# Ordering of the second layer's differential-attention combine against the attention transposes, in a kernel that splits those transposes between the Tensor and Vector engines

A Trainium2 kernel in raw Bass, reviewed for correctness before it was run.

## The reference

~~~python
import math
import jax, jax.numpy as jnp
from jax import lax
import numpy as np
D_MODEL = 2048
BATCH = 1
SEQ = 256
DEPTH = 2
HEAD_DIM = 128
N_MIX_HEADS = D_MODEL // HEAD_DIM
A_HEADS = 3 * N_MIX_HEADS // 4
A_WIDTH = A_HEADS * HEAD_DIM
B_GROUPS = N_MIX_HEADS - A_HEADS
B_GROUP_DIM = HEAD_DIM
B_WIDTH = B_GROUPS * B_GROUP_DIM
EVEN_IN_WIDTH = 3 * A_WIDTH + B_WIDTH
DILATED_CONFIGS = ((128, 1), (512, 4), (2048, 16))
C_HEADS = D_MODEL // (2 * HEAD_DIM)
C_QK_WIDTH = C_HEADS * 2 * HEAD_DIM
C_V_DIM = 2 * HEAD_DIM
ODD_IN_WIDTH = 2 * C_QK_WIDTH + C_HEADS * C_V_DIM
D_FF = 4 * D_MODEL
NUM_BUCKETS = 32
MAX_DISTANCE = 1024
BIAS_HEADS = A_HEADS + C_HEADS
Q_BLOCK = 128
NORM_EPS = 1e-6
NEG_INF = -1e30
N_EVEN = (DEPTH + 1) // 2
N_ODD = DEPTH // 2
kernel_name = "hybrid_dilated_fourier_diffattn_encoder"
def rmsnorm(x, g):
    xf = x.astype(jnp.float32)
    y = xf * lax.rsqrt(jnp.mean(xf * xf, axis=-1, keepdims=True) + NORM_EPS)
    return (y * g.astype(jnp.float32)).astype(x.dtype)
def t5_bucket(rel):
    half = NUM_BUCKETS // 2
    base = jnp.where(rel > 0, half, 0)
    n = jnp.abs(rel)
    max_exact = half // 2
    nf = jnp.maximum(n, 1).astype(jnp.float32)
    large = max_exact + (jnp.log(nf / max_exact) / math.log(MAX_DISTANCE / max_exact)
                         * (half - max_exact)).astype(jnp.int32)
    large = jnp.minimum(large, half - 1)
    return base + jnp.where(n < max_exact, n, large)
def dilated_branch(q, k, v, table_a, window, dil):
    B, S, H, Dh = q.shape
    half = window // (2 * dil)
    qb = half
    L = S // dil
    nb = -(-L // qb)
    Lp = nb * qb
    def to_cls(t):
        t = t.reshape(B, L, dil, H, Dh).transpose(0, 2, 1, 3, 4)
        return jnp.pad(t, ((0, 0), (0, 0), (0, Lp - L), (0, 0), (0, 0)))
    def band(t):
        tp = jnp.pad(t, ((0, 0), (0, 0), (qb, qb), (0, 0), (0, 0)))
        tp = tp.reshape(B, dil, nb + 2, qb, H, Dh)
        return jnp.concatenate([tp[:, :, :-2], tp[:, :, 1:-1], tp[:, :, 2:]], axis=3)
    qblk = to_cls(q).reshape(B, dil, nb, qb, H, Dh)
    kband = band(to_cls(k))
    vband = band(to_cls(v)).astype(jnp.float32)
    qi = jnp.arange(qb)
    kj = jnp.arange(3 * qb)
    rel = kj[None, :] - qb - qi[:, None]
    t_key = jnp.arange(nb)[:, None] * qb + kj[None, :] - qb
    key_ok = (t_key >= 0) & (t_key < L)
    mask = (jnp.abs(rel) <= half)[None] & key_ok[:, None, :]
    bias = table_a.astype(jnp.float32)[t5_bucket(rel * dil)].transpose(2, 0, 1)
    logits = jnp.einsum('bcnqhd,bcnkhd->bcnhqk', qblk, kband).astype(jnp.float32)
    logits = logits * (1.0 / math.sqrt(Dh)) + bias[None, None, None]
    logits = jnp.where(mask[None, None, :, None], logits, NEG_INF)
    m = jnp.max(logits, axis=-1, keepdims=True)
    p = jnp.exp(logits - m)
    den = jnp.sum(p, axis=-1)
    o = jnp.einsum('bcnhqk,bcnkhd->bcnqhd', p, vband)
    o = o / den.transpose(0, 1, 2, 4, 3)[..., None]
    lse = (m[..., 0] + jnp.log(den)).transpose(0, 1, 2, 4, 3)
    o = o.reshape(B, dil, Lp, H, Dh)[:, :, :L].transpose(0, 2, 1, 3, 4).reshape(B, S, H, Dh)
    lse = lse.reshape(B, dil, Lp, H)[:, :, :L].transpose(0, 2, 1, 3).reshape(B, S, H)
    return o, lse
def dilated_attention(q, k, v, table_a):
    outs, lses = [], []
    for window, dil in DILATED_CONFIGS:
        o, l = dilated_branch(q, k, v, table_a, window, dil)
        outs.append(o)
        lses.append(l)
    w = jax.nn.softmax(jnp.stack(lses, axis=0), axis=0)
    return jnp.sum(w[..., None] * jnp.stack(outs, axis=0), axis=0)
def fourier_mix(u, w_f):
    B, S, _ = u.shape
    g = u.reshape(B, S, B_GROUPS, B_GROUP_DIM).astype(jnp.float32)
    f = jnp.fft.fft2(g, axes=(1, 3), norm='ortho').real
    return jnp.einsum('bsgc,gce->bsge', f, w_f.astype(jnp.float32)).reshape(B, S, B_WIDTH)
def even_mixer(h, w_in, w_f, w_out, table):
    B, S, _ = h.shape
    proj = h @ w_in
    qa = proj[..., :A_WIDTH].reshape(B, S, A_HEADS, HEAD_DIM)
    ka = proj[..., A_WIDTH:2 * A_WIDTH].reshape(B, S, A_HEADS, HEAD_DIM)
    va = proj[..., 2 * A_WIDTH:3 * A_WIDTH].reshape(B, S, A_HEADS, HEAD_DIM)
    ub = proj[..., 3 * A_WIDTH:]
    oa = dilated_attention(qa, ka, va, table[:, :A_HEADS]).reshape(B, S, A_WIDTH)
    ob = fourier_mix(ub, w_f)
    return jnp.concatenate([oa, ob], axis=-1).astype(h.dtype) @ w_out
def diff_attention(h, w_qkv, w_out, lq1, lk1, lq2, lk2, subln_g, table, layer_idx):
    B, S, _ = h.shape
    lambda_init = 0.8 - 0.6 * math.exp(-0.3 * layer_idx)
    proj = h @ w_qkv
    q = proj[..., :C_QK_WIDTH].reshape(B, S, C_HEADS, 2, HEAD_DIM)
    k = proj[..., C_QK_WIDTH:2 * C_QK_WIDTH].reshape(B, S, C_HEADS, 2, HEAD_DIM)
    v = proj[..., 2 * C_QK_WIDTH:].reshape(B, S, C_HEADS, C_V_DIM).astype(jnp.float32)
    f32 = jnp.float32
    lam = (jnp.exp(jnp.sum(lq1.astype(f32) * lk1.astype(f32)))
           - jnp.exp(jnp.sum(lq2.astype(f32) * lk2.astype(f32))) + lambda_init)
    table_c = table[:, A_HEADS:].astype(f32)
    nqb = S // Q_BLOCK
    qblocks = jnp.moveaxis(q.reshape(B, nqb, Q_BLOCK, C_HEADS, 2, HEAD_DIM), 1, 0)
    kpos = jnp.arange(S)
    scale = 1.0 / math.sqrt(HEAD_DIM)
    def one_block(args):
        qb, i = args
        qpos = i * Q_BLOCK + jnp.arange(Q_BLOCK)
        rel = kpos[None, :] - qpos[:, None]
        bias = table_c[t5_bucket(rel)].transpose(2, 0, 1)
        logits = jnp.einsum('bqhcd,bkhcd->bhcqk', qb, k).astype(f32) * scale
        p = jax.nn.softmax(logits + bias[None, :, None], axis=-1)
        a = p[:, :, 0] - lam * p[:, :, 1]
        return jnp.einsum('bhqk,bkhe->bqhe', a, v)
    o = lax.map(one_block, (qblocks, jnp.arange(nqb)))
    o = jnp.moveaxis(o, 0, 1).reshape(B, S, C_HEADS, C_V_DIM)
    o = rmsnorm(o, subln_g) * (1.0 - lambda_init)
    return o.reshape(B, S, C_HEADS * C_V_DIM).astype(h.dtype) @ w_out
def sqrelu_mlp(h, w1, w2):
    return jnp.square(jax.nn.relu(h @ w1)) @ w2
def setup_inputs(seed: int = 0) -> dict:
    key = jax.random.key(seed)
    ks = jax.random.split(key, 20)
    f32 = jnp.float32
    nrm = lambda k, shape, s: jax.random.normal(k, shape, f32) * s
    return {
        'x': nrm(ks[0], (BATCH, SEQ, D_MODEL), 1.0),
        'norm_mix_g': 1.0 + nrm(ks[1], (DEPTH, D_MODEL), 0.02),
        'norm_ffn_g': 1.0 + nrm(ks[2], (DEPTH, D_MODEL), 0.02),
        'norm_final_g': 1.0 + nrm(ks[3], (D_MODEL,), 0.02),
        'rel_bias_table': nrm(ks[4], (NUM_BUCKETS, BIAS_HEADS), 0.3),
        'w_in_even': nrm(ks[5], (N_EVEN, D_MODEL, EVEN_IN_WIDTH), D_MODEL ** -0.5),
        'w_fnet': nrm(ks[6], (N_EVEN, B_GROUPS, B_GROUP_DIM, B_GROUP_DIM), B_GROUP_DIM ** -0.5),
        'w_out_even': nrm(ks[7], (N_EVEN, D_MODEL, D_MODEL), D_MODEL ** -0.5),
        'w_qkv_odd': nrm(ks[8], (N_ODD, D_MODEL, ODD_IN_WIDTH), D_MODEL ** -0.5),
        'lambda_q1': nrm(ks[9], (N_ODD, HEAD_DIM), 0.1),
        'lambda_k1': nrm(ks[10], (N_ODD, HEAD_DIM), 0.1),
        'lambda_q2': nrm(ks[11], (N_ODD, HEAD_DIM), 0.1),
        'lambda_k2': nrm(ks[12], (N_ODD, HEAD_DIM), 0.1),
        'subln_g': 1.0 + nrm(ks[13], (N_ODD, C_V_DIM), 0.02),
        'w_out_odd': nrm(ks[14], (N_ODD, D_MODEL, D_MODEL), D_MODEL ** -0.5),
        'w_ff1': nrm(ks[15], (DEPTH, D_MODEL, D_FF), D_MODEL ** -0.5),
        'w_ff2': nrm(ks[16], (DEPTH, D_FF, D_MODEL), 0.5 * D_FF ** -0.5),
    }
def reference(x, norm_mix_g, norm_ffn_g, norm_final_g, rel_bias_table, w_in_even, w_fnet,
              w_out_even, w_qkv_odd, lambda_q1, lambda_k1, lambda_q2, lambda_k2, subln_g,
              w_out_odd, w_ff1, w_ff2):
    for i in range(DEPTH):
        h = rmsnorm(x, norm_mix_g[i])
        j = i // 2
        if i % 2 == 0:
            x = x + even_mixer(h, w_in_even[j], w_fnet[j], w_out_even[j], rel_bias_table)
        else:
            x = x + diff_attention(h, w_qkv_odd[j], w_out_odd[j], lambda_q1[j], lambda_k1[j],
                                   lambda_q2[j], lambda_k2[j], subln_g[j], rel_bias_table, i)
        x = x + sqrelu_mlp(rmsnorm(x, norm_ffn_g[i]), w_ff1[i], w_ff2[i])
    return rmsnorm(x, norm_final_g)
_drawn_inputs = setup_inputs
def setup_inputs(seed=0):
    import zlib
    import numpy as np
    out = dict(_drawn_inputs(seed))
    spreads = {}
    factors = {'norm_mix_g': 3.287,
     'norm_ffn_g': 3.589,
     'norm_final_g': 8.68,
     'lambda_q1': 3.092,
     'subln_g': 35.814,
     'lambda_q2': 3.531}
    for name, (base, spread) in spreads.items():
        noise = np.random.default_rng([zlib.crc32(name.encode()), seed]).standard_normal(out[name].shape)
        drawn = base * np.exp(spread * noise) if base else spread * noise
        out[name] = __import__('jax').numpy.asarray(drawn.astype(out[name].dtype))
    for name, factor in factors.items():
        out[name] = (out[name] * factor).astype(out[name].dtype)
    return out
~~~

## The kernel before

This version deadlocked:

~~~text
DeadlockException: Deadlock detected!
simulate(): machine quiescent with 14 timeline(s) still parked — deadlock:
  core 0 I-12532: parked on SemWait { wait: SyncWait { sync_type: semaphore, id: 165, ant_name: Some("attn_ready"), wait_mode: sem_ge_imm, wait_value: Some(26), wait_reg: None }, receive_overhead_ns: 12 }
  core 0 I-17295: parked on SemWait { wait: SyncWait { sync_type: semaphore, id: 132, ant_name: Some("lo_ready"), wait_mode: sem_ge_reg, wait_value: None, wait_reg: Some("SP_tmp_124") }, receive_overhead_ns: 0 }
  core 0 I-1890: parked on SemWait { wait: SyncWait { sync_type: semaphore, id: 133, ant_name: Some("w_used"), wait_mode: sem_ge_imm, wait_value: Some(380), wait_reg: None }, receive_overhead_ns: 8 }
  core 0 I-1892: parked on DeviceAcquire { device: Engine { engine: Activation, component: WAIT_STAGE }, role: OTHER, parts: DeviceParts { mask: 65535, mode: 0 } }
  core 0 I-276: parked on SemWait { wait: SyncWait { sync_type: semaphore, id: 176, ant_name: Some("omean_ready"), wait_mode: sem_ge_reg, wait_value: None, wait_reg: Some("Pool_tmp_273") }, receive_overhead_ns: 35 }
  core 0 I-277: parked on DeviceAcquire { device: Engine { engine: Pool, component: WAIT_STAGE }, role: OTHER, parts: DeviceParts { mask: 65535, mode: 0 } }
  core 0 I-5512: parked on SemWait { wait: SyncWait { sync_type: semaphore, id: 168, ant_name: Some("pt_ready"), wait_mode: sem_ge_imm, wait_value: Some(12), wait_reg: None }, receive_overhead_ns: 7 }
[cut]
~~~

Parts that the change does not touch are left out, as marked.

~~~python
from contextlib import ExitStack
import math
import numpy as np
import concourse.bass as bass
from concourse import mybir
F32 = mybir.dt.float32
F32R = mybir.dt.float32r
ALU = mybir.AluOpType
ACT = mybir.ActivationFunctionType
AX_X = mybir.AxisListType.X
P = 128
D = 2048
SEQ = 256
KT = D // P
QT = SEQ // P
A_HEADS, GROUPS, C_HEADS = 12, 4, 8
HEADS = A_HEADS + C_HEADS
BUCKETS = 32
FF_CHUNKS = 4
EPS = 1e-6
SCALE = 1.0 / math.sqrt(P)
LAMBDA_INIT = 0.8 - 0.6 * math.exp(-0.3 * 1)
LINE = 2 * SEQ
QUAD = 32
QUADS = P // QUAD
HALF = KT // 2 * P
RAW_SLOTS = 4
RING = 4
WIDE = 4 * P
COL_GROUPS = D // WIDE
OPEN = 4
N0 = 2 * OPEN
OPEN_RING = RING * HALF // WIDE
CHUNKS = ((0, 1), (1, 2), (2, 3), (3, 4), (4, 5), (5, 6), (6, 8), (8, 10), (10, 12), (12, 14), (14, 16))
CHUNK_OF = {lo: c for c, (lo, hi) in enumerate(CHUNKS)}
WARM = 9
# ... lines 37 to 48 left out
UNITS = U_FF1 + 2 * KT * FF_CHUNKS
# ... lines 50 to 67 left out
G_LAST = G_FF1 + COL_GROUPS * (FF_CHUNKS - 1)
TILES = WIDE // P
UP_GROUPS = COL_GROUPS * FF_CHUNKS
# ... lines 71 to 78 left out
SQUARES = QT * COL_GROUPS
BIAS_FIRST = 4
Y_DVE = ((0, D // 2, D), (1, 6 * P, 11 * P), (1, 11 * P, D))
Y_ACT = ((0, 0, D // 2), (1, 0, 6 * P))
def trunk(nc, first_x, x_fm, x_tok, opening, weights, final_gain, subln, lambdas, positions, w_fnet,
          channel_dft, position_dft, identity, out):
    ctx = ExitStack()
    with ctx:
        def sb(name, shape, dt=F32):
            return ctx.enter_context(nc.sbuf_tensor(name, shape, dt))
        def pb(name, shape):
            return ctx.enter_context(nc.psum_tensor(name, shape, F32))
        def sem(name):
            return ctx.enter_context(nc.semaphore(name))
# ... lines 93 to 176 left out
        bias_line = nc.dram_tensor("bias_line", (HEADS, LINE), F32, kind="Internal").ap()
        attn_store = nc.dram_tensor("attn_store", (P, 2 * SEQ), F32, kind="Internal").ap()
# ... lines 179 to 202 left out
        qk_hi, qk_ready = sem("qk_hi"), sem("qk_ready")
        pt_ready, pt_copied, pt_split = sem("pt_ready"), sem("pt_copied"), sem("pt_split")
        attn_blocked, attn_stored, attn_turned = sem("attn_blocked"), sem("attn_stored"), sem("attn_turned")
        o_ready = sem("o_ready")
# ... lines 207 to 331 left out
        def _(act):
# ... lines 333 to 407 left out
            def copy_attn(n):
                def step():
# ... lines 410 to 415 left out
                    else:
                        act.wait_ge(pt_ready, tensor_turns(n) + 1)
                        act.activation(attn_t[:, 0, :, :], ps_attn_t[:, :, ::-1], ACT.Copy).then_inc(pt_copied, 1)
                return step
# ... lines 420 to 627 left out
        def _(dve):
# ... lines 629 to 742 left out
                        dve.scalar_tensor_tensor(v[:, 1, t, :], v_banks[layer][t], rstd_col[:, t:t + 1],
                                                 v[:, 0, t, :].bitcast(F32), ALU.mult, ALU.subtract
                                                 ).then_inc(v_split, 1)
                return step
            def score_rows(m, s, exps_before, head):
                def step():
                    dve.wait_ge(scores_ready, s + 1)
                    if exps_before:
                        dve.wait_ge(exp_done, exps_before)
                    if s and by_vector(s - 1):
                        dve.wait_ge(attn_blocked, s)
                    dve.tensor_tensor(logits[:, m, :, :], ps_scores[m][:], bias[:, head, :, :], ALU.add
                                      ).then_inc(scores_read, 1)
                    dve.wait_ge(scores_read, s + 1)
                    dve.tensor_reduce(row_max[:, m, :], logits[:, m, :, :], AX_X, ALU.max).then_inc(max_done, 1)
                    dve.wait_ge(max_done, s + 1)
                    dve.tensor_scalar(neg_max[:, m, :], row_max[:, m, :], -1.0, None, ALU.mult
                                      ).then_inc(neg_ready, 1)
                return step
            def lo_attn(n):
                def step():
                    dve.wait_ge(pt_copied, n + 1)
                    if by_vector(n):
                        for kt in range(QT):
                            ins = dve.tensor_tensor(token_blocks(attn_t[:, 1, kt, :]), turned_rows(turned_attn, kt),
                                                    token_blocks(attn_t[:, 0, kt, :].bitcast(F32)), ALU.subtract)
                        ins.then_inc(pt_split, 1)
                    else:
                        dve.tensor_tensor(attn_t[:, 1, :, :], ps_attn_t[:, :, ::-1], attn_t[:, 0, :, :].bitcast(F32),
                                          ALU.subtract).then_inc(pt_split, 1)
                return step
            def open_lo_part(k):
                dve.wait_ge(open_hi, k + 1)
                dve.tensor_tensor(lo_open[:, k % OPEN_RING, :], raw_open[:, k, :],
                                  hi_open[:, k % OPEN_RING, :].bitcast(F32), ALU.subtract).then_inc(open_lo, 1)
            dve.wait_ge(x_landed[0], 16)
            dve.tensor_scalar(gx[:, 0, 0:SEQ], summed, gain[:, N_MIX0, 0:1], None, ALU.mult).then_inc(gx_hi, 1)
            for k in range(KT):
                lo_gx(N_MIX0, k, x_first[:, k, :] if k else summed, k)
                open_lo_part(k)
            dve.wait_ge(ones_ready, 1)
            dve.wait_ge(small_landed, 16 * 3)
            dve.tensor_tensor(lam_prod[:], lam_in[:, 0:4:2], lam_in[:, 1:4:2], ALU.mult).then_inc(lam_steps, 1)
            dve.tensor_scalar(sub_gain[:], sub_gain_in[:], 1.0 - LAMBDA_INIT, None, ALU.mult).then_inc(lam_steps, 1)
            def fold_squares(b, blocks, cols):
                dve.wait_ge(*blocks)
                dve.tensor_tensor(x_squares[:, 0, 0:cols], x_squares[:, 0, 0:cols], b, ALU.add).then_inc(x_folded, 1)
            split_lo(8)
            fold_squares(x_squares[:, 1, :], (sq_done, QT * 2), 4 * SEQ)
            split_lo(9)
            for b in range(2, KT // 4):
                dve.wait_ge(sq_done, QT * (b + 1))
                fold_squares(x_squares[:, b, :], (x_folded, b - 1), 4 * SEQ)
            fold_squares(x_squares[:, 0, 2 * SEQ:4 * SEQ], (x_folded, 3), 2 * SEQ)
            fold_squares(x_squares[:, 0, SEQ:2 * SEQ], (x_folded, 4), SEQ)
            split_lo(10)
            dve.wait_ge(sums_ready, 1)
            dve.tensor_scalar(mean_sq[:], ps_aux[:, SEQ:SEQ + QT], EPS, None, ALU.add).then_inc(mean_ready, 1)
            split_lo(11)
            def negative_lambda():
                dve.wait_ge(lam_exp_ready, 1)
                dve.tensor_tensor(lam_diff[:], lam_exp[:, 1:2], lam_exp[:, 0:1], ALU.subtract).then_inc(lam_steps, 1)
                dve.wait_ge(lam_steps, 3)
                dve.tensor_scalar(neg_lam[:], lam_diff[:], -LAMBDA_INIT, None, ALU.add).then_inc(lam_steps, 1)
            def normalise(h):
                def step():
                    dve.wait_ge(exp_done, QT * (h + 1))
                    if h:
                        dve.wait_ge(attn_ready, QT * h)
                    dve.reciprocal(row_inv[:, 0, :], row_sum[:, 0, :]).then_inc(soft_steps, 1)
                    dve.wait_ge(soft_steps, h + 1)
                    for t in range(QT):
                        dve.tensor_scalar(probs[:, 0, t, :], probs[:, 0, t, :], row_inv[:, 0, t:t + 1], None, ALU.mult
                                          ).then_inc(attn_ready, 1)
                return step
            def turn_attn(n):
                def step():
                    k = vector_turns(n)
                    dve.wait_ge(attn_ready, QT * (n + 1))
                    if k:
                        dve.wait_ge(attn_stored, 16 * k)
                    dve.transpose(blocks_out(attn_blocks0), blocks_in(attn_of(n))
                                  ).then_inc(attn_blocked, 1)
                return step
            def lo_part(tile, source):
                def step():
                    dve.wait_ge(mid_hi, MADE0[tile] + 1)
                    dve.tensor_tensor(mid[:, tile, SEQ:], source, mid[:, tile, 0:SEQ].bitcast(F32),
                                      ALU.subtract).then_inc(mid_ready, 1)
                return step
            def lo_att0(h):
                return lo_part(h, ps_o[:, 0:SEQ])
            def lo_mix(g):
                return lo_part(A_HEADS + g, ps_aux[:, 0:SEQ])
            def clear_fold():
                dve.wait_ge(map_ready, 1)
                dve.memset(u_fold[:, 1, 0:1], 0.0).then_inc(u_steps, 1)
                dve.memset(u_all[:, SEQ:SEQ + 1 + P], 0.0).then_inc(u_steps, 1)
            q, k = q_t[:, :, ::-1], k_t[:]
            for h in range(A_HEADS):
                if h == 2:
                    clear_fold()
                u, w, g = head0_unit(h), head0_narrow(h), h - MIX_HEAD0
                to_q, to_k = heads_part(w, q, 2 * h, SCALE), heads_part(w + 1, k, 2 * h + 1)
                if h == 0:
                    narrow(u, w, to_q, before=[values_lo(0, 0, 0)], first=[token_rstd(N_MIX0)])
                    narrow(u + 1, w + 1, to_k)
                    dve.wait_ge(bias_first, 16 * QT)
                else:
                    narrow(u, w, to_q, second=([lo_att0(h - 2)] if h > 1 else []) + ([lo_mix(g - 1)] if g > 0 else []) +
                           ([negative_lambda] if h == 1 else []))
                    narrow(u + 1, w + 1, to_k, second=[lo_attn(h - 1)])
                if h == BIAS_FIRST:
                    dve.wait_ge(bias_rest, 16 * QT)
                softmax = [score_rows(0, h, QT * h, h), normalise(h)] + ([turn_attn(h)] if by_vector(h) else [])
                if g >= 0:
                    narrow(u + 2, w + 2, fourier_part(w + 2, g), first=softmax)
                else:
                    last = h % V_HEADS0 == V_HEADS0 - 1
                    group = h // V_HEADS0 + 1
                    quarter(u + 2, first=softmax, second=[values_lo(0, group, group)] if last else [])
            def wide_stage(u0, g0, n, banks, last):
                for g in range(COL_GROUPS):
                    for q in range(4):
                        u, group = u0 + 4 * g + q, g0 + g
                        if g == 0 and q < 3:
                            quarter(u, **last[q])
                        elif q == 3:
                            quarter(u, first=[add_group(u, group, g, banks), turn_x(n, group, g, 0)],
                                    second=[turn_x(n, group, g, 1)])
                        elif q == 0:
                            quarter(u, first=[turn_x(n, group - 1, g - 1, 2)], second=[turn_x(n, group - 1, g - 1, 3)])
                        elif q == 1:
                            quarter(u, first=[turned_lo(n, g - 1)])
                        else:
                            quarter(u)
            def norm_end(n):
                group, g = groups_before(n) - 1, COL_GROUPS - 1
                return (dict(first=[token_stats(n), turn_x(n, group, g, 2)], second=[turn_x(n, group, g, 3)]),
                        dict(first=[turned_lo(n, g)]))
            none = dict()
            wide_stage(U_OUT0, G_OUT0, N_FFN0, out_banks,
                       (dict(first=[lo_att0(A_HEADS - 2), lo_attn(A_HEADS - 1)], second=[lo_mix(GROUPS - 1)]),
                        dict(first=[lo_att0(A_HEADS - 1)]), none))
            def turn_hidden(J, m, i, oJ=0, om=0):
                def step():
                    dve.wait_ge(squared, QT * (J + 1) + QT * oJ)
                    if J % UP_GROUPS:
                        dve.wait_ge(mid_ready, m + om)
                    else:
                        dve.wait_ge(gx_ready, KT * ((N_FFN0, N_FFN1)[J // UP_GROUPS] + 1))
                    for j in range(QUADS):
                        ins = dve.transpose(turned_blocks[j * QUAD:(j + 1) * QUAD, :, :, i, :],
                                            hidden_blocks[i * QUAD:(i + 1) * QUAD, :, :, j, :])
                    ins.then_inc(hidden_turned, 1)
                return step
            def lo_hidden(g, m, om=0):
                def step():
                    for j in range(0, TILES, 2):
                        f = TILES * g + j
                        dve.wait_ge(mid_hi, m + j + 2 + om)
                        dve.tensor_tensor(mid[:, f:f + 2, SEQ:], turned[:, j:j + 2, :],
                                          mid[:, f:f + 2, 0:SEQ].bitcast(F32), ALU.subtract).then_inc(mid_ready, 2)
                return step
            def hidden_end(J, g, m, oJ=0, om=0):
                return (dict(first=[turn_hidden(J, m, 2, oJ, om)], second=[turn_hidden(J, m, 3, oJ, om)]),
                        dict(first=[lo_hidden(g, m, om)]))
            def up_group(J, u, g, m, n, o=0, oJ=0, om=0):
                end = (none, none)
                if g:
                    end = hidden_end(J - 1, g - 1, m - TILES, oJ, om)
                elif n is not None:
                    end = norm_end(n)
                quarter(u, o, **end[0])
                quarter(u + 1, o, **end[1])
                quarter(u + 2, o)
                quarter(u + 3, o, first=[turn_hidden(J, m, 0, oJ, om)], second=[turn_hidden(J, m, 1, oJ, om)])
            def down_group(u, G, g, J, m, o=0, oG=0, om=0):
                end = hidden_end(J, COL_GROUPS - 1, m, oG, om) if g == 0 else (none, none)
                quarter(u, o, **end[0])
                quarter(u + 1, o, **end[1])
                quarter(u + 2, o)
                quarter(u + 3, o, first=[add_group(u + 3, G, g, ffn_banks, o, oG)])
            dve.wait_ge(qk_ready, 2 * A_HEADS)
            feed_forward(dve, 0, up_group, down_group)
            wide_stage(U_QKV1 - KT, G_OUT1 - COL_GROUPS, N_MIX1, ffn_banks,
                       hidden_end(UP_GROUPS - 1, COL_GROUPS - 1, MID_ATT1 - TILES) + (none,))
            def combine(h):
                def step():
                    n = A_HEADS + 4 * h
                    dve.wait_ge(exp_done, QT * A_HEADS + 4 * (h + 1))
                    dve.wait_ge(attn_ready, QT * (A_HEADS + h))
                    dve.reciprocal(row_inv[:], row_sum[:]).then_inc(soft_steps, 1)
                    dve.wait_ge(soft_steps, n + 1)
                    dve.tensor_scalar(lam_inv[:], row_inv[:, 1, :], neg_lam[:], None, ALU.mult
                                      ).then_inc(soft_steps, 1)
                    for t in range(QT):
                        dve.tensor_scalar(part0[:, t, :], probs[:, 0, t, :], row_inv[:, 0, t:t + 1], None, ALU.mult
                                          ).then_inc(soft_steps, 1)
                    dve.wait_ge(soft_steps, n + 4)
                    dve.wait_ge(pt_ready, A_HEADS + h)
                    for t in range(QT):
                        dve.scalar_tensor_tensor(attn[:, t, :], probs[:, 1, t, :], lam_inv[:, t:t + 1],
                                                 part0[:, t, :], ALU.mult, ALU.add).then_inc(attn_ready, 1)
                return step
            def head_norm(h):
                def step():
                    dve.wait_ge(osq_done, QT * (h + 1))
                    dve.tensor_scalar(o_mean, o_sum, 1.0 / (2 * P), EPS, ALU.mult, ALU.add
                                      ).then_inc(omean_ready, 1)
                    dve.wait_ge(oinv_ready, h + 1)
                    if h:
                        dve.wait_ge(ot_ready, h)
                    for t in range(QT):
                        dve.tensor_scalar(o_norm[:, t, :], ps_o[:, t * SEQ:(t + 1) * SEQ], o_inv[:, t:t + 1], None,
                                          ALU.mult).then_inc(onorm_ready, 1)
                return step
            def lo_att1(h):
                def step():
                    dve.wait_ge(mid_hi, MID_ATT1 + 2 * (h + 1))
                    for j in range(2):
                        t = 2 * h + j
                        dve.scalar_tensor_tensor(mid[:, t, SEQ:], attn_flat[:, j * SEQ:(j + 1) * SEQ],
                                                 sub_gain[:, j:j + 1], mid[:, t, 0:SEQ].bitcast(F32),
                                                 ALU.mult, ALU.subtract).then_inc(mid_ready, 1)
                return step
            def scores1(m, h):
                return score_rows(m, A_HEADS + 2 * h + m, QT * A_HEADS + 4 * h, h)
            end = norm_end(N_MIX1)
            quarter(U_QKV1, **end[0])
            quarter(U_QKV1 + 1, **end[1])
            quarter(U_QKV1 + 2)
            quarter(U_QKV1 + 3, second=[values_lo(1, 0, 3)])
            dve.wait_ge(bias_second, 16 * QT)
            dve.wait_ge(lam_steps, 4)
            for h in range(C_HEADS):
                u, w, n = head1_unit(h), head1_narrow(h), 2 * A_HEADS + 4 * h
                lean_before = h - 1 >= LEAN1
                to_qa, to_ka = heads_part(w, q, n, SCALE), heads_part(w + 1, k, n + 1)
                to_qb, to_kb = heads_part(w + 2, q, n + 2, SCALE), heads_part(w + 3, k, n + 3)
                if h == 0:
                    narrow(u, w, to_qa, first=[token_rstd(N_MIX1)])
                    narrow(u + 1, w + 1, to_ka)
                elif not lean_before:
                    narrow(u, w, to_qa)
                    last_values = C_HEADS // V_HEADS1 - 1
                    narrow(u + 1, w + 1, to_ka, before=[head_norm(h - 1)], second=[lo_att1(h - 1)] +
                           ([values_lo(1, last_values, 3 + last_values)] if h == LEAN1 else []))
                else:
                    narrow(u, w, to_qa, first=[scores1(1, h - 1), combine(h - 1)])
                    narrow(u + 1, w + 1, to_ka, second=[lo_attn(A_HEADS + h - 1)])
                narrow(u + 2, w + 2, to_qb, first=[scores1(0, h)])
                if lean_before:
                    narrow(u + 3, w + 3, to_kb, before=[head_norm(h - 1)], second=[lo_att1(h - 1)])
                else:
                    narrow(u + 3, w + 3, to_kb)
                if h < LEAN1:
                    last = h % V_HEADS1 == V_HEADS1 - 1
                    group_v = h // V_HEADS1 + 1
                    quarter(u + 4, first=[scores1(1, h), combine(h)])
                    quarter(u + 5, second=[lo_attn(A_HEADS + h)] +
                            ([values_lo(1, group_v, 3 + group_v)] if last and h < LEAN1 - 1 else []))
            end = C_HEADS - 1
            wide_stage(U_OUT1, G_OUT1, N_FFN1, out_banks,
                       (dict(first=[scores1(1, end), combine(end)]), dict(before=[lo_attn(HEADS - 1)]),
                        dict(before=[head_norm(end)], first=[lo_att1(end)])))
            dve.wait_ge(qk_ready, 2 * A_HEADS + 4 * C_HEADS)
            feed_forward(dve, 1, up_group, down_group)
            end = hidden_end(2 * UP_GROUPS - 1, COL_GROUPS - 1, MID_FF1 + KT * FF_CHUNKS - TILES)
            def gained(t, g):
                dve.wait_ge(x_done, QT * (G_LAST + g) + t + 1)
                dve.tensor_tensor(y[:, t, columns(g)], x[:, t, columns(g)], gain_row[:, columns(g)], ALU.mult
                                  ).then_inc(y_gained, 1)
            def gain_group(g):
                def step():
                    dve.wait_ge(gain_row_landed, 16)
                    for t in range(QT):
                        gained(t, g)
                return step
            for g in range(COL_GROUPS):
                for part in range(4):
                    u = UNITS - KT + 4 * g + part
                    if g == 0 and part < 2:
                        quarter(u, **end[part])
                    elif u < UNITS - 2:
                        quarter(u, first=[add_group(u, G_LAST + g, g, ffn_banks)] if part == 3 else [],
                                second=[gain_group(g - 1)] if g and part == 0 else [])
            last = COL_GROUPS - 1
            for t in range(QT):
                dve.wait_ge(*((first_rows_done, G_LAST + COL_GROUPS), (last_rows_done, 1))[t])
                dve.tensor_tensor(x[:, t, columns(last)], x[:, t, columns(last)], ffn_banks[last][t], ALU.add
                                  ).then_inc(x_done, 1)
                gained(t, last)
                dve.wait_ge(sq_done, SQUARES * N_FINAL + QT * last + t + 1)
                dve.tensor_reduce(mean_sq[:, t:t + 1], token_parts[:, t:t + 1, :], AX_X, ALU.add
                                  ).then_inc(mean_ready, 1)
                dve.wait_ge(inv_ready, N_FINAL + t + 1)
                dve.wait_ge(y_gained, QT * last + t + 1)
                for tokens, lo, hi in Y_DVE:
                    if tokens == t:
                        dve.tensor_scalar(y[:, t, lo:hi], y[:, t, lo:hi], rstd_col[:, t:t + 1], None, ALU.mult
                                          ).then_inc(y_ready, 1)
        @block.tensor
        def _(pe):
            def narrow_half(n, w, kts, o=0, hooks=None):
                hooks = hooks or {}
                pe.wait_ge(lo_ready, n + 1 - N0 + 2 * o)
                for j, kt in enumerate(kts):
                    for step in hooks.get(j, ()):
                        step()
                    pe.matmul(acc[w % 2][:], w_hi[:, n % RING, j * P:(j + 1) * P], gx[:, kt, :], start=kt == 0,
                              stop=False)
                    if j % 2:
                        for i in (j - 1, j):
                            ins = pe.matmul(acc[w % 2][:, SEQ:], w_lo[:, n % RING, i * P:(i + 1) * P],
                                            gx[:, kts[i], 0:SEQ], start=False, stop=kts[i] == KT - 1)
                ins.then_inc(w_used, 1)
                for step in hooks.get(KT // 2, ()):
                    step()
            FIRST, SECOND = range(0, KT // 2), range(KT // 2, KT)
            def narrow(u, w, o=0, ow=0, hooks=({}, {})):
                if w > 1:
                    pe.wait_ge(acc_free, w - 1 + ow)
                narrow_half(2 * u, w, FIRST, o, hooks[0])
                narrow_half(2 * u + 1, w, SECOND, o, hooks[1])
            def wide_half(n, part, q, operand, banks, o=0, free=(), between=(), done=None, order=range(KT)):
                pe.wait_ge(lo_ready, n + 1 - N0 + 2 * o)
                for t in range(QT):
                    if t:
                        for step in between:
                            step()
                    if free:
                        free[t]()
                    for i in range(2):
                        at = 4 * q + 2 * part + i
                        tile, cols = order[at], slice(i * WIDE, (i + 1) * WIDE)
                        hi, lo = (operand[:, tile, a * SEQ + t * P:a * SEQ + (t + 1) * P] for a in range(2))
                        pe.matmul(banks[t], hi, w_hi[:, n % RING, cols], start=at == 0, stop=False)
                        pe.matmul(banks[t], hi, w_lo[:, n % RING, cols], start=False, stop=False)
                        ins = pe.matmul(banks[t], lo, w_hi[:, n % RING, cols], start=False, stop=at == KT - 1)
                    if t == 0 and done is not None:
                        ins.then_inc(done, 1)
                ins.then_inc(w_used, 1)
            def quarter(u, q, operand, banks, done, o=0, free=(), tiles=None, middle=(), late=(), after=(),
                        order=range(KT)):
                for part in range(2):
                    if tiles is not None:
                        ready, count = tiles
                        pe.wait_ge(ready, count + 4 * q + 2 * part + 2)
                    wide_half(2 * u + part, part, q, operand, banks, o, free if part == q == 0 else (),
                              late if part else (), done if part == 1 and q == 3 else None, order)
                    for step in after if part else middle:
                        step()
            def added(count):
                def step():
                    pe.wait_ge(x_done, count)
                return step
            def values_quarter(layer, group, count, u, q, **hooks):
                def split(t):
                    def step():
                        if count:
                            pe.wait_ge(v_split, QT * count)
                    return step
                quarter(u, q, gx, v_banks[layer], v_first_done, free=(split(0), split(1)), **hooks)
            def spread(n):
                def step():
                    pe.wait_ge(inv_ready, n + 1)
                    for t in range(QT):
                        ins = pe.matmul(spread_bank[(N_MIX0, N_MIX1).index(n)][:, t * P:(t + 1) * P],
                                        rstd_col[:, t:t + 1].to_broadcast([P, P]), ident[:], start=True, stop=True)
                    ins.then_inc(bcast_ready, 1)
                return step
            def split_matmul(out, lhsT, rhs, start, stop):
                for i, (a, b) in enumerate(((0, 1), (1, 0), (0, 0))):
                    ins = pe.matmul(out, lhsT(a), rhs(b), start=start and i == 0, stop=stop and i == 2)
                return ins
            def scores(m, qk, read):
                def step():
                    pe.wait_ge(qk_ready, qk)
                    if read:
                        pe.wait_ge(scores_read, read)
                    for t in range(QT):
                        ins = split_matmul(ps_scores[m][:, t, :], lambda a: q_t[:, a, t * P:(t + 1) * P],
                                           lambda b: k_t[:, b, :], True, True)
                    ins.then_inc(scores_ready, 1)
                return step
            def turn_attn(n):
                def step():
                    pe.wait_ge(attn_ready, QT * (n + 1))
                    if n == 0:
                        pe.wait_ge(map_copied, 1)
                    elif n <= A_HEADS:
                        pe.wait_ge(pt_split, n)
                    else:
                        pe.wait_ge(mid_ready, MID_ATT1 + 2 * (n - A_HEADS))
                    for kt in range(QT):
                        for t in range(QT):
                            ins = pe.transpose(ps_attn_t[:, kt, t * P:(t + 1) * P],
                                               attn_of(n)[:, t, kt * P:(kt + 1) * P], ident[:])
                    ins.then_inc(pt_ready, 1)
                return step
            def attend0(h):
# ... lines 1145 to 1369 left out
def feed_forward(eng, layer, up_group, down_group):
# ... lines 1371 to 1378 left out
    def down(chunk, c=0):
        u, m = u0 + 2 * KT * chunk + KT, m0 + KT * (chunk + 1) - TILES
        G, J = g0 + COL_GROUPS * chunk, j0 + COL_GROUPS * (chunk + 1) - 1
# ... lines 1382 to 1441 left out
def kernel(x, norm_mix_g, norm_ffn_g, norm_final_g, rel_bias_table, w_in_even, w_fnet, w_out_even, w_qkv_odd,
# ... lines 1443 to 1465 left out
    aps = {name: nc.dram_tensor(f"{name}_dram", a.shape, mybir.dt.from_np(a.dtype), kind="ExternalInput").ap()
           for name, a in arrays.items()}
    out = nc.dram_tensor("out_dram", (SEQ, D), F32, kind="ExternalOutput").ap()
# ... lines 1469 to 1472 left out
~~~

## The change

Some first-layer heads have their attention matrix transposed by the Vector engine and a DRAM round trip; the remaining heads, and all second-layer heads, are transposed by the Tensor engine. `pt_ready` counts only the Tensor-engine transposes. `combine(h)` rewrites the `attn` tile, so it must wait until the Tensor engine has read the previous head's contents. The wait is now expressed in Tensor-engine transposes through `tensor_turns(A_HEADS + h)`, the same counting that `copy_attn` uses.

~~~diff
--- before.py
+++ after.py
@@ -939,9 +939,9 @@
                     for t in range(QT):
                         dve.tensor_scalar(part0[:, t, :], probs[:, 0, t, :], row_inv[:, 0, t:t + 1], None, ALU.mult
                                           ).then_inc(soft_steps, 1)
                     dve.wait_ge(soft_steps, n + 4)
-                    dve.wait_ge(pt_ready, A_HEADS + h)
+                    dve.wait_ge(pt_ready, tensor_turns(A_HEADS + h))
                     for t in range(QT):
                         dve.scalar_tensor_tensor(attn[:, t, :], probs[:, 1, t, :], lam_inv[:, t:t + 1],
                                                  part0[:, t, :], ALU.mult, ALU.add).then_inc(attn_ready, 1)
                 return step
~~~

## The check

The check is the build for the chip, then a run in the instruction-level simulator with its race detector on. The run must end, and the outputs must be finite and agree with the reference within bounds. The ways it can end:

A. it passes
B. a data race: two accesses to the same memory (SBUF, PSUM or DRAM) that nothing orders, a PSUM bank conflict among them
C. a semaphore race: a wait that different increments can meet, or an increment or clear that is not ordered with a wait and can change what the wait sees
D. deadlock or hang: instructions wait on each other for ever, whether the build finds the cycle, the simulator stops, or the run times out
E. NaN or inf turns up in an output or on the way
F. wrong values: finite, but they differ from the reference by more than the check allows
G. a read of memory that was never written or still holds another tile's data, or an access out of bounds
H. the build refuses the kernel: no space, an operand or instruction that the hardware rules do not allow, or a check of the builder such as low-precision accumulation
I. the chip stops the program with an error

## The review, before the run

**The changed wait.** In the code shown, `pt_ready` has one producer, `ins.then_inc(pt_ready, 1)` in the Tensor engine's `turn_attn(n)`. `copy_attn(n)` waits for `tensor_turns(n) + 1`, so `tensor_turns(n)` must count Tensor-engine turns among heads 0..n-1. The old value for h = 0 was 12, reachable only if all 12 first-layer heads were turned by the Tensor engine. The dump shows that wait (`pt_ready` >= 12) facing a wait for `attn_ready` >= 26. That is `QT * (n + 1)` with n = 12, the Tensor engine's `turn_attn(12)`. The two waits form the cycle.

With the change, combine(0) asks for `tensor_turns(12)`, which every earlier tensor turn has already supplied. It then raises `attn_ready` from 24 to 26 and `turn_attn(12)` can run. For h >= 1, combine(h) asks for `tensor_turns(12) + h`, which is exactly the turn of head 12+h-1, the last reader of `attn`. The wait is neither too weak nor too strong. `lo_attn(A_HEADS + h - 1)` also precedes combine(h) on the Vector engine and waits for `pt_copied`, which implies the same turn.

If every first-layer head is turned by vector, the h = 0 wait is for 0 and passes at once. No `attn` contents have been handed to the Tensor engine by then.

**Remaining deadlock.**
- `score_rows` waits `attn_blocked, s` when `by_vector(s - 1)`. The count reaches s only if heads 0..s-1 are all vector heads. The earlier run got past every first-layer head and past s = 13, so the vector heads are a prefix and head 12 is not one. Later s values stay outside that prefix.
- `soft_steps`: 12 increments in layer 0, then 4 per combine (one reciprocal, one `lam_inv`, two `part0`). The waits `n + 1` and `n + 4` with `n = A_HEADS + 4 * h` match.
- `exp_done`: 24 + 4(h+1) matches four exps per head.
- `pt_copied` and `pt_split` count both kinds of turn, so `n + 1` in `lo_attn` and `pt_split, n` on the Tensor engine remain correct.

**Races on the vector path.**
- `probs` is read by the Vector engine's transpose. The next head's exp follows `neg_ready`, which comes after the `attn_blocked` wait. Safe.
- `attn_blocks0` is rewritten after `attn_stored, 16 * k`, with one store in flight. Safe.
- `attn_store` and `turned_attn` are reused only after the next `attn_blocked`. That follows `lo_attn` of the previous head, which waits for `pt_copied`. ACT's hidden branch presumably waits for `attn_turned` before that copy.
- If `attn` or `part0` shares bytes with these staging buffers, `lo_attn(11)` has already waited for the final copy before combine(0).
- Head 11's reads of `ps_attn_t` are guarded at n = 12 by `pt_split` 12, and the reads of the later heads afterwards by `mid_ready`.

**Semaphore race.** The wait moves to a lower threshold on a semaphore with one visible incrementing engine. No new ambiguity appears.

**Scope and build.** `tensor_turns` is used in the ACT body and `vector_turns` in the Vector body, so both are probably defined above the blocks. A zero wait should be legal.

**Least trusted place.** The layout of the vector turn deserves the least trust: `blocks_in`, `blocks_out`, `turned_rows` and `token_blocks` are not shown. The Trainium skill's VectorE page says its transpose works only on 32×32 blocks, so the DRAM trip must move blocks between quadrants. The path must also undo the token reversal that the tensor path handles with `ps_attn_t[:, :, ::-1]`. The previous run stopped before any output was compared, so wrong values remain possible. The hidden DMA waits come next, though layer 0 ran through them. Numerics are unchanged by this edit: hi and lo parts are still formed by a copy and a subtraction.

Chances: A 64%, B 9%, C 3%, D 7%, E 1%, F 12%, G 2%, H 2%, I 0%.

Forecast: A

## The result

The version passed the check. It also gave the right result on a Trainium2 chip.

## Why

**The cycle that was removed.** In the Vector engine's code, `combine(0)` had `dve.wait_ge(pt_ready, A_HEADS + h)`, a wait for 12. It stands before the two `scalar_tensor_tensor` instructions that write `attn` and end in `.then_inc(attn_ready, 1)`.

In the Tensor engine's code, `turn_attn(12)` has `pe.wait_ge(attn_ready, QT * (n + 1))`, a wait for 26. It stands before the transposes and their `ins.then_inc(pt_ready, 1)`. Layer 0 leaves `attn_ready` at 24, two per `normalise` over twelve heads, and only `combine(0)` can bring it to 26.

`pt_ready` is raised only by Tensor-engine turns. With at least one first-layer head turned by the Vector engine, it stands below 12 when layer 1 begins. The Vector engine therefore waits for the Tensor engine's next turn, and that turn waits for the Vector engine's writes. The dump shows both values, 12 and 26. It names no engine on those two lines, but the new version differs only in this wait and the run now ends.

**Why the new count fits.** `dve.wait_ge(pt_ready, tensor_turns(A_HEADS + h))` counts Tensor-engine turns among the heads before 12+h. For h = 0 those are turns of layer 0 alone, and none of them needs `combine(0)`. For h = 1 the count includes `turn_attn(12)`, which read the `attn` that `combine(1)` overwrites.

ACT's `act.wait_ge(pt_ready, tensor_turns(n) + 1)` uses the same count for a different purpose. It wants the turn of head n itself, hence the extra one. That extra one in `combine` would restore the deadlock, since it would ask for the turn of the head whose `attn` is still to be written (not run).

**Protection of `attn`.** A count one too small would loosen this wait. A second chain would still hold, however. `lo_attn(A_HEADS + h - 1)` comes earlier on the Vector engine and waits `dve.wait_ge(pt_copied, n + 1)`. ACT's copy in turn waits for that head's `pt_ready`. Whether the check passes with the looser wait was not run.

**The other counters of `combine`.** `soft_steps` gets one increment per head from `normalise`, so 12, and then four per `combine`. The waits for `n + 1` and `n + 4` with `n = A_HEADS + 4 * h` match. One `part0` step too few would have parked the engine at the second wait.

**The shared transposed tile.** `pt_copied` and `pt_split` are counted in heads, whichever engine does the turn. `lo_attn` signals `pt_split` on both branches, so `pe.wait_ge(pt_split, n)` at n = 12 gets all twelve. Converting these waits to `tensor_turns` as well would have weakened them (not run).

**The staging buffers.** The Vector engine's `turn_attn` waits `dve.wait_ge(attn_stored, 16 * k)` before it rewrites `attn_blocks0`. `k` is `vector_turns(n)`, which by its name counts earlier vector turns, so with one store per turn every earlier store has landed. `score_rows` waits `attn_blocked` up to `s` after a vector head. That is satisfiable only if heads 0 to s-1 are all vector heads, and the completed run shows that the choice of heads allows it.

**What stays open.** The number of vector heads, the definitions of `by_vector`, `tensor_turns` and `vector_turns`, and ACT's handling of the DRAM trip are in parts left out. The right result supports the layout of that path but does not show its steps. The other parked waits in the dump (`omean_ready`, `w_used`, `lo_ready`) are not traced here. They ended with the one edit.

## On a chip

The simulator orders engines and DMAs by its own timing, while the Trainium skill's DMA page says that only a transfer's full completion count shows that its data has landed; the code waits for multiples of 16 on `attn_stored`, but the other DMA waits of that DRAM trip are left out above. The version did give the right result on a Trainium2 chip; how far that covers other timings rests on nothing shown.

## The review in hindsight

The forecast was right. The deciding step was "combine(0) asks for `tensor_turns(12)`, which every earlier tensor turn has already supplied", together with the check that combine(h) needs "exactly the turn of head 12+h-1". The first shows that the cycle is gone and the second that the wait still protects `attn`. Finding the independent chain through `lo_attn` and `pt_copied` closed the race question for `attn` as well.

One step was thinner than it sounds. "Later s values stay outside that prefix" does not follow from the earlier run, which stopped before any score row past s = 13. What supports it is the statement under the change that all second-layer heads are turned by the Tensor engine, and in the code that the Vector engine's `turn_attn` is queued only in the first-layer loop. Neither fixes `by_vector(s - 1)` where `s - 1` passes the last head, 19. The completed run settled it.

"The two waits form the cycle" also took the engines of the two dump lines from the code, since the lines do not name them. The run after the edit bears that reading out.

## What to carry to other kernels

When some trips of a loop move to another engine, look up every wait on the semaphore that the old engine raised, and recount it in the trips that engine still does. A wait that counts all trips can then ask for an increment that lies behind the waiter itself, as `pt_ready` 12 did here. Semaphores raised once per trip on both paths keep the full count, so their waits need no recount. Where a moved trip reads a buffer, check also that the buffer's next writer waits for the new engine's read. For each new count, check both that it is reachable before the waiter's own signal and that it still covers the last reader of the buffer to be overwritten.
